# A change to a kernel

A Trainium2 kernel in Tile. Each change is traced through the code before it is run; then its result is given, and at the end why.

## The inputs

From the reference program:

~~~python
D_MODEL = 2048
BATCH = 1
SEQ = 512
DEPTH = 1
CHUNK = 64
M_HEADS = 4
M_HEAD_DIM = 256
M_WIDTH = M_HEADS * M_HEAD_DIM
CONV_WIDTH = 4
FORGET_BIAS_LO = 3.0
FORGET_BIAS_HI = 6.0
A_HEADS = 8
A_HEAD_DIM = 128
A_WIDTH = A_HEADS * A_HEAD_DIM
LEFT_CHUNKS = 8
BAND = (LEFT_CHUNKS + 1) * CHUNK
MAX_REL = 128
N_REL = MAX_REL + CHUNK
N_BRANCH = 2
IN_COLS = 5 * M_WIDTH + 2 * M_HEADS + 4 * A_WIDTH + N_BRANCH * D_MODEL
EPS = 1e-6
kernel_name = "hybrid_mlstm_chunkattn_gated_block"
_drawn_inputs = setup_inputs
def setup_inputs(seed: int = 0) -> dict:
    key = jax.random.key(seed)
    ks = jax.random.split(key, 16)
    f32 = jnp.float32
    nrm = lambda k, shape: jax.random.normal(k, shape, f32)
    forget_b = jnp.linspace(FORGET_BIAS_LO, FORGET_BIAS_HI, M_HEADS).astype(f32)
    b_if = jnp.concatenate([0.1 * nrm(ks[6], (DEPTH, M_HEADS)),
                            forget_b[None] + 0.1 * nrm(ks[7], (DEPTH, M_HEADS))], axis=-1)
    return {
        "x": nrm(ks[0], (BATCH, SEQ, D_MODEL)),
        "c": nrm(ks[1], (BATCH, D_MODEL)),
        "w_ada": 0.5 * D_MODEL ** -0.5 * nrm(ks[2], (DEPTH, D_MODEL, 3 * D_MODEL)),
        "b_ada": 0.02 * nrm(ks[3], (DEPTH, 3 * D_MODEL)),
        "norm_g": 1.0 + 0.02 * nrm(ks[4], (DEPTH, D_MODEL)),
        "w_in": D_MODEL ** -0.5 * nrm(ks[5], (DEPTH, D_MODEL, IN_COLS)),
        "b_if": b_if,
        "conv_w": CONV_WIDTH ** -0.5 * nrm(ks[8], (DEPTH, CONV_WIDTH, 2 * M_WIDTH)),
        "conv_b": 0.02 * nrm(ks[9], (DEPTH, 2 * M_WIDTH)),
        "mh_norm_g": 1.0 + 0.02 * nrm(ks[10], (DEPTH, M_WIDTH)),
        "rel_bias": 0.1 * nrm(ks[11], (DEPTH, A_HEADS, N_REL)),
        "w_proj_m": M_WIDTH ** -0.5 * nrm(ks[12], (DEPTH, M_WIDTH, D_MODEL)),
        "w_proj_a": A_WIDTH ** -0.5 * nrm(ks[13], (DEPTH, A_WIDTH, D_MODEL)),
        "w_out": D_MODEL ** -0.5 * nrm(ks[14], (DEPTH, D_MODEL, D_MODEL)),
        "final_norm_g": 1.0 + 0.02 * nrm(ks[15], (D_MODEL,)),
    }
def setup_inputs(seed=0):
    import zlib
    import numpy as np
    out = dict(_drawn_inputs(seed))
    spreads = {}
    factors = {'b_ada': 8.0,
     'norm_g': 8.0,
     'conv_w': 3.78,
     'conv_b': 8.0,
     'mh_norm_g': 8.0,
     'rel_bias': 8.0,
     'final_norm_g': 2.747}
    for name, (base, spread) in spreads.items():
        noise = np.random.default_rng([zlib.crc32(name.encode()), seed]).standard_normal(out[name].shape)
        drawn = base * np.exp(spread * noise) if base else spread * noise
        out[name] = __import__('jax').numpy.asarray(drawn.astype(out[name].dtype))
    for name, factor in factors.items():
        out[name] = (out[name] * factor).astype(out[name].dtype)
    return out
~~~

## The kernel

This version passes the check below.

~~~python
from contextlib import ExitStack
import numpy as np
import concourse.bass as bass
import concourse.tile as tile
from concourse import mybir
from concourse._compat import with_exitstack
F32 = mybir.dt.float32
F16 = mybir.dt.float16
BF16 = mybir.dt.bfloat16
I32 = mybir.dt.int32
U32 = mybir.dt.uint32
AF = mybir.ActivationFunctionType
ALU = mybir.AluOpType
AX = mybir.AxisListType
PSUM = bass.MemoryType.PSUM
P = 128
D = 2048
S = 512
KT = D // P
NT = S // P
M_H, M_DH, M_W = 4, 256, 1024
A_H, A_DH, A_W = 8, 128, 1024
CONV = 4
EPS = 1e-6
NEG = -1.0e30
OFF_MQ, OFF_MK, OFF_MV, OFF_MO, OFF_MZ = 0, 1024, 2048, 3072, 4096
OFF_GATE = 5120
OFF_AQ = 5128
OFF_AK, OFF_AV, OFF_AZ = OFF_AQ + 1024, OFF_AQ + 2048, OFF_AQ + 3072
OFF_GM = OFF_AQ + 4096
OFF_GA = OFF_GM + D
PRE = [("q", 0), ("k", 0), ("z", 0), ("q", 1), ("k", 1), ("z", 1), ("q", 2)]
NPRE = len(PRE)
A_OFF = {"q": OFF_AQ, "k": OFF_AK, "v": OFF_AV, "z": OFF_AZ}
M_OFF = {"mq": OFF_MQ, "mk": OFF_MK, "mv": OFF_MV, "mo": OFF_MO, "mz": OFF_MZ}
ATT = [("k", 2), ("q", 3), ("v", 0), ("z", 2), ("k", 3), ("v", 2), ("z", 3), ("q", 4), ("k", 4), ("z", 4),
       ("v", 4), ("q", 5), ("k", 5), ("z", 5), ("if", 0), ("q", 6), ("k", 6), ("z", 6), ("v", 6),
       ("q", 7), ("k", 7), ("z", 7)]
def plan():
    u = []
    for kind, h in ATT:
        u += [(kind, h, 0), (kind, h, 1)] if kind == "v" else [(kind, h, 0)]
    for h in range(M_H):
        for kind in ("mq", "mk", "mv", "mo", "mz"):
            u += [(kind, h, 0), (kind, h, 1)]
    for d in range(0, KT, 2):
        u += [("ga", d, 0), ("ga", d + 1, 0), ("pa", d, 0), ("gm", d, 0), ("gm", d + 1, 0), ("pm", d, 0)]
    for b in range(8):
        u += [("out", b, 0), ("out", b, 1)]
    return u
PAIRS = ("v", "mv", "out")
VC = M_DH + 2
@with_exitstack
def block_kernel(ctx: ExitStack, tc: tile.TileContext, A, out):
    nc = tc.nc
    V, ACT, PE = nc.vector, nc.scalar, nc.tensor
    const = ctx.enter_context(tc.tile_pool(name="const", bufs=1))
    big = ctx.enter_context(tc.tile_pool(name="big", bufs=1))
    stage = ctx.enter_context(tc.tile_pool(name="stage", bufs=6))
    wp = ctx.enter_context(tc.tile_pool(name="wp", bufs=5))
    tp = ctx.enter_context(tc.tile_pool(name="tp", bufs=5))
    small = ctx.enter_context(tc.tile_pool(name="small", bufs=4))
    paux = ctx.enter_context(tc.tile_pool(name="paux", bufs=1, space=PSUM))
    pmm = ctx.enter_context(tc.tile_pool(name="pmm", bufs=3, space=PSUM))
    pa = ctx.enter_context(tc.tile_pool(name="pa", bufs=4, space=PSUM))
    def load_const(name, shape, pool=None):
        t = (pool or const).tile(shape, F32, name=name)
        nc.sync.dma_start(t, A[name])
        return t
    def tmp(name):
        return tp.tile([P, S + 4], F32, tag="t", name=name)
    def bank(name):
        return pa.tile([P, S], F32, tag="pa", name=name)
    def mm_bank(name):
        return pmm.tile([P, S], F32, tag="mm", name=name)
    hsp = big.tile([P, 2, KT, S], F16, tag="A", name="hsp")
    B = big.tile([P, KT + 1, S], F32, tag="B", name="B")
    xT = B[:, 0:KT, :]
    cT = load_const("cT", [P, KT])
    for g in range(4):
        nc.sync.dma_start(xT[:, g * 4:(g + 1) * 4, :], A["xT"][:, g * 4:(g + 1) * 4, :])
    b_ada = load_const("b_ada", [P, 48])
    norm_g = load_const("norm_g", [P, KT])
    ones = const.tile([P, P], F32, name="ones")
    V.memset(ones, 1.0)
    onesb = const.tile([P, P], BF16, name="onesb")
    V.memset(onesb, 1.0)
    eps = const.tile([P, 1], F32, name="eps")
    V.memset(eps, EPS)
    junk = const.tile([P, 2048], BF16, name="junk")
    def times(a, col, imm, name, n=1):
        t = small.tile([P, n], F32, tag=f"tm{n}", name=f"tm_{name}", bufs=16)
        if col is None:
            V.tensor_scalar(t, a, imm, None, ALU.mult)
        else:
            V.tensor_scalar(t, a, col, imm, ALU.mult, ALU.mult)
        return t
    def tot_of(cols, name):
        tot = paux.tile([P, 512], F32, tag="aux", name=f"tot_{name}")
        for m, c in enumerate(cols):
            PE.matmul(tot[:, 0:1], lhsT=ones if c.dtype == F32 else onesb, rhs=c, start=(m == 0), stop=(m == len(cols) - 1))
        return tot
    def scale_of(tot, name, pool=None):
        pool = pool or small
        u = small.tile([P, 1], U32, tag="u", name=f"u_{name}")
        V.tensor_scalar(u, tot[:, 0:1].bitcast(U32), 24, None, ALU.logical_shift_right)
        kw = {} if pool is const else {"bufs": 12}
        sc = pool.tile([P, 1], F32, name=f"sc_{name}", **({} if pool is const else dict(tag="sc", **kw)))
        V.tensor_scalar(sc.bitcast(I32), u, -8388608.0, 204.0 * 8388608.0, ALU.mult, ALU.add)
        inv = pool.tile([P, 1], F32, name=f"inv_{name}", **({} if pool is const else dict(tag="inv", **kw)))
        V.tensor_scalar(inv.bitcast(I32), u, 8388608.0, 50.0 * 8388608.0, ALU.mult, ALU.add)
        return sc, inv
    def split(hi, lo, src, s_):
        ACT.activation(hi, src, AF.Copy, scale=s_)
        V.scalar_tensor_tensor(lo, src, s_, hi, ALU.mult, ALU.subtract)
    units = plan()
    NU = len(units)
    lead = [0] * NU
    for i, (kind, _, part) in enumerate(units):
        lead[i] = i - 1 if kind in PAIRS and part == 1 else i
    size = [KT * 8 if kind == "if" else 2048 for kind, _, _ in units]
    st, ssq, tots, scs, W = {}, {}, {}, {}, {}
    at = dict(dma=0, sq=0, tot=0, sc=0, sp=0)
    def pair_end(n):
        n = min(n, NU)
        return n + 1 if n < NU and lead[n] != n else n
    def do_dma(n):
        while at["dma"] < min(n, NU):
            i = at["dma"]
            st[i] = stage.tile([P, 2048], F32, tag="stage", name=f"st_{i}")
            nc.sync.dma_start(st[i][:, 0:size[i]], A["w_if"] if units[i][0] == "if" else A["w_u"][wu_index(i)])
            at["dma"] += 1
    def wu_index(i):
        return i - 1 if i > UIF else i
    UIF = units.index(("if", 0, 0))
    def do_squares(n):
        n = pair_end(n)
        do_dma(n)
        while at["sq"] < n:
            i = at["sq"]
            ssq[i] = small.tile([P, 1], BF16, tag="ssq", name=f"ssq_{i}", bufs=8)
            with nc.allow_low_precision(reason="only the exponent of the sum is used"):
                ACT.activation(junk[:, 0:size[i]], st[i][:, 0:size[i]], AF.Square, accum_out=ssq[i])
            at["sq"] += 1
    def do_tots():
        while at["tot"] < at["sq"]:
            i = at["tot"]
            n = 2 if i + 1 < NU and lead[i + 1] == i else 1
            do_scales()
            tots[i] = tot_of([ssq[i + m] for m in range(n)], f"w{i}")
            at["tot"] += n
    def do_scales():
        while at["sc"] < at["tot"]:
            i = at["sc"]
            scs[i] = scale_of(tots[i], f"w{i}")
            at["sc"] += 1
            if i + 1 < NU and lead[i + 1] == i:
                scs[i + 1] = scs[i]
                at["sc"] += 1
    def do_split(n):
        while at["sp"] < min(n, at["sc"]):
            i = at["sp"]
            w = wp.tile([P, 2, 2048], F16, tag="w", name=f"w_{i}")
            c = slice(0, size[i])
            split(w[:, 0, c], w[:, 1, c], st[i][:, c], scs[i][0])
            W[i] = w
            at["sp"] += 1
    att_pool = tc.tile_pool(name="att", bufs=1)
    att = att_pool.__enter__()
    sb, fac = {}, {("z", 0): 0.5, ("z", 1): 0.5}
    def qkz_tile(kind, name):
        return att.tile([P, S], F32, tag=kind, name=name, bufs=2 if kind == "k" else 3)
    sc_c = const.tile([P, KT], F32, name="silu_c")
    th_c = small.tile([P, KT], F32, tag="thc", name="th_c", bufs=1)
    ACT.activation(th_c, cT, AF.Tanh, scale=0.5)
    V.scalar_tensor_tensor(sc_c, th_c, 1.0, cT, ALU.add, ALU.mult)
    V.tensor_scalar(sc_c, sc_c, 0.5, None, ALU.mult)
    wpre, ac = {}, {}
    groups = [(k, k + 1) for k in range(0, KT - 2, 2)] + [(KT - 2,), (KT - 1,)]
    adas = {g: [] for g in range(len(groups))}
    def ada_load(g, n):
        ks = groups[g]
        total = 4 if len(ks) == 2 or ks[0] == KT - 1 else 2
        cols = 256 * len(ks)
        nj = KT // total
        for _ in range(n):
            m = len(adas[g])
            if m == total:
                return
            t = stage.tile([P, 2048], F32, tag="stage", name=f"ada_{g}_{m}")
            o = m * nj * cols
            if len(ks) == 2:
                nc.sync.dma_start(t[:, 0:nj * cols], A["w_ada2"][g][:, o:o + nj * cols])
            else:
                nc.sync.dma_start(t[:, 0:nj * cols], A["w_ada1"][ks[0] - KT + 2][:, o:o + nj * cols])
            adas[g].append((t, m * nj, nj, cols))
            if m == total - 1 and ks[0] % 2 == 0:
                wpre_load(ks[0])
    def wpre_load(k):
        w = wp.tile([P, 2, 2048], F16, tag="w", name=f"wpre_{k}").bitcast(F32).rearrange("p a b -> p (a b)")
        nc.sync.dma_start(w[:, 0:2 * NPRE * P], A["w_pre"][k // 2])
        wpre[k] = wpre[k + 1] = w
    def matvec(t, a, j0, nj, cols):
        for n in range(nj):
            j = j0 + n
            d, w = a[j % 2], t[:, n * cols:(n + 1) * cols]
            if j < 2:
                V.tensor_scalar(d, w, sc_c[:, j:j + 1], None, ALU.mult)
            else:
                V.scalar_tensor_tensor(d, w, sc_c[:, j:j + 1], d, ALU.mult, ALU.add)
            if j == KT - 1:
                V.tensor_tensor(a[0], a[0], a[1], ALU.add)
    def matvec_sum(a, cols, name):
        pm = paux.tile([P, 512], F32, tag="aux", name=f"pm_{name}")
        for v in range(cols // P):
            PE.matmul(pm[:, v:v + 1], lhsT=a[:, v * P:(v + 1) * P], rhs=ones[:, 0:1], start=True, stop=True)
        return pm
    def acc(g):
        for t, j0, nj, cols in adas[g]:
            if j0 == 0:
                ac[g] = [qkz_tile(x, f"ac_{g}_{x}")[:, 0:cols] for x in "qz"]
            matvec(t, ac[g], j0, nj, cols)
    modc = const.tile([P, KT, 2], F32, name="modc")
    ssq_h = const.tile([P, KT], F32, name="ssq_h")
    def mod(g):
        ks = groups[g]
        c = slice(ks[0], ks[-1] + 1)
        pm = matvec_sum(ac[g][0], 256 * len(ks), f"ada{g}")
        V.tensor_tensor(modc[:, c, :], pm[:, 0:2 * len(ks)].rearrange("p (k e) -> p k e", e=2),
                        b_ada[:, 2 * ks[0]:2 * ks[0] + 2 * len(ks)].rearrange("p (k e) -> p k e", e=2), ALU.add)
        for k in ks:
            V.scalar_tensor_tensor(modc[:, k, 0:1], modc[:, k, 0:1], 1.0, norm_g[:, k:k + 1], ALU.add, ALU.mult)
            ACT.activation(xT[:, k, :], xT[:, k, :], AF.Identity, scale=modc[:, k, 0:1], bias=modc[:, k, 1:2])
            ACT.activation(junk[:, 0:S], xT[:, k, :], AF.Square, accum_out=ssq_h[:, k:k + 1])
    ada_load(0, 4)
    ada_load(1, 2)
    sqs = qkz_tile("q", "sqs")
    for k in range(KT):
        if k == 0:
            ACT.activation(sqs, xT[:, k, :], AF.Square)
        else:
            sq = tmp(f"sq_{k}")[:, 0:S]
            ACT.activation(sq, xT[:, k, :], AF.Square)
            V.tensor_tensor(sqs, sqs, sq, ALU.add)
    pss = paux.tile([P, 512], F32, tag="aux", name="pss")
    PE.matmul(pss, lhsT=ones, rhs=sqs, start=True, stop=True)
    rstd = tmp("rstd")[:, 0:S]
    ACT.activation(rstd, pss, AF.Sqrt, scale=1.0 / D, bias=eps)
    V.reciprocal(rstd, rstd)
    for k in range(KT):
        (V if k < 2 else nc.gpsimd).tensor_tensor(xT[:, k, :], xT[:, k, :], rstd, ALU.mult)
    acc(0)
    accs = [mm_bank(f"pre_{i}") if i < 3 else bank(f"pre_{i}") for i in range(NPRE)]
    mod(0)
    def tiles(k, i0, i1):
        for i in range(i0, i1):
            o = (k % 2) * NPRE * P + i * P
            PE.matmul(accs[i], lhsT=wpre[k][:, o:o + P], rhs=xT[:, k, :], start=(k == 0), stop=(k == KT - 1))
    for g, ks in enumerate(groups[:-1]):
        ada_load(g + 1, 4)
        if g + 2 < len(groups):
            ada_load(g + 2, 2)
        acc(g + 1)
        for k in ks[:-1]:
            tiles(k, 0, NPRE)
        tiles(ks[-1], 0, 5)
        mod(g + 1)
        tiles(ks[-1], 5, NPRE)
    do_dma(3)
    ident = load_const("ident", [P, P])
    tri = load_const("tri", [P, P], att)
    low = load_const("low", [P, P], att)
    sel = load_const("sel", [M_H, M_H, P], att)
    mask4 = load_const("mask4", [P, P], att)
    conv_w = load_const("conv_w", [P, KT, CONV])
    conv_b = load_const("conv_b", [P, KT])
    mh_g = load_const("mh_g", [P, M_W // P])
    bif = load_const("bif", [P, NT, 8])
    do_dma(6)
    k = KT - 1
    tiles(k, 0, 3)
    hs = const.tile([P, 1], F32, name="hs")
    V.tensor_reduce(hs, ssq_h, AX.X, ALU.add)
    tot_h = tot_of([hs], "h")
    s_h, i_h = scale_of(tot_h, "h", const)
    do_squares(1)
    tiles(k, 3, 6)
    do_tots()
    tiles(k, 6, NPRE)
    do_scales()
    def pre_out(i):
        kind, h = PRE[i]
        t = qkz_tile(kind, f"{kind}{h}")
        if kind == "q":
            V.tensor_scalar(t, accs[i], A_DH ** -0.5, None, ALU.mult)
        elif kind == "k":
            ACT.activation(t, accs[i], AF.Copy)
        else:
            th = tmp(f"th_z{h}")[:, 0:S]
            ACT.activation(th, accs[i], AF.Tanh, scale=0.5)
            V.scalar_tensor_tensor(t, th, 1.0, accs[i], ALU.add, ALU.mult)
        sb[kind, h] = t
    def split_h(k0, k1):
        for k in range(k0, k1):
            split(hsp[:, 0, k, :], hsp[:, 1, k, :], xT[:, k, :], s_h)
    pre_out(0)
    split_h(0, 1)
    do_split(1)
    split_h(1, 8)
    do_squares(2)
    split_h(8, KT)
    h_hi, h_lo = hsp[:, 0], hsp[:, 1]
    def feat_mm(ps, w, xhi, xlo, nk, o=0, half=None):
        for k in range(nk):
            if half and k == nk // 2:
                half()
            hi, lo = w[:, 0, o + k * P:o + (k + 1) * P], w[:, 1, o + k * P:o + (k + 1) * P]
            PE.matmul(ps, lhsT=hi, rhs=xhi(k), start=(k == 0), stop=False)
            PE.matmul(ps, lhsT=hi, rhs=xlo(k), start=False, stop=False)
            PE.matmul(ps, lhsT=lo, rhs=xhi(k), start=False, stop=(k == nk - 1))
    def tok_step(ps, t, ws, x, k):
        w, c = ws[k // 8], slice((k % 8) * 256, (k % 8 + 1) * 256)
        ts = slice(t * P, (t + 1) * P)
        PE.matmul(ps, lhsT=x[:, 0, k, ts], rhs=w[:, 0, c], start=(k == 0), stop=False)
        PE.matmul(ps, lhsT=x[:, 0, k, ts], rhs=w[:, 1, c], start=False, stop=False)
        PE.matmul(ps, lhsT=x[:, 1, k, ts], rhs=w[:, 0, c], start=False, stop=(k == KT - 1))
    def tok_mm(ps, t, ws, x):
        for k in range(KT):
            tok_step(ps, t, ws, x, k)
    def xh(k):
        return h_hi[:, k, :]
    def xl(k):
        return h_lo[:, k, :]
    def yhi(o):
        return lambda k: B[:, o + k + 1, :].bitcast(F16)[:, 0:S]
    def ylo(o):
        return lambda k: B[:, o + k + 1, :].bitcast(F16)[:, S:2 * S]
    ssq_y = const.tile([P, 2, 8], F32, name="ssq_y")
    ssq_m = const.tile([P, KT], F32, name="ssq_m")
    gatec = const.tile([P, KT], F32, name="gatec")
    y_sc = {}
    lf = const.tile([P, NT, M_H], F32, name="lf")
    ig = const.tile([P, NT, M_H], F32, name="ig")
    gts = const.tile([P, NT, 8], F32, name="gts")
    ccol = const.tile([P, 10, M_H], F32, name="ccol")
    emc = const.tile([P, NT, M_H], F32, name="emc")
    P_, A_ = "P", "A"
    OFF = [0, 4, 7, 9]
    def attention():
        ROW = [0, 1, 3, 6]
        bias = {}
        def load_bias(h):
            if h < A_H:
                bias[h] = att.tile([P, S], F32, tag="bias", name=f"bias_{h}")
                nc.sync.dma_start(bias[h], A["bias"][h])
        load_bias(0)
        for h in range(A_H):
            if h == 6:
                yield from decays()
                yield P_
            while not (("q", h) in sb and ("k", h) in sb):
                yield P_
            q, k = sb["q", h], sb["k", h]
            ps = []
            for i in range(NT):
                n = (i + 1) * P
                p = bank(f"s_{h}_{i}")
                PE.matmul(p[:, 0:n], lhsT=q[:, i * P:(i + 1) * P], rhs=k[:, 0:n], start=True, stop=True)
                ps.append(p)
            yield A_
            s = att.tile([P, 10, P], F32, tag="wt", name=f"s_{h}")
            for i in range(NT):
                n = (i + 1) * P
                si = s[:, ROW[i]:ROW[i] + i + 1, :].rearrange("p a b -> p (a b)")
                V.tensor_tensor(si, ps[i][:, 0:n], bias[h][:, S - n:S], ALU.add)
                mx = small.tile([P, 1], F32, tag="mx", name=f"mx_{h}_{i}")
                V.tensor_reduce(mx, si, AX.X, ALU.max, negate=True)
                sm = small.tile([P, 1], F32, tag="sm", name=f"sm_{h}_{i}")
                ACT.activation(si, si, AF.Exp, bias=mx, accum_out=sm)
                V.reciprocal(sm, sm)
                V.tensor_scalar(si, si, sm, None, ALU.mult)
            load_bias(h + 1)
            yield P_
            pt = []
            for j in range(NT):
                p = pa.tile([P, NT, P], F32, tag="pa", name=f"pt_{h}_{j}")
                for i in range(j, NT):
                    PE.transpose(p[:, i - j, :], s[:, ROW[i] + j, :], ident)
                pt.append(p)
            yield A_
            pT = B[:, 4:7, :].rearrange("p a (b c) -> p (a b) c", c=P)
            for j in range(NT):
                d = pT[:, OFF[j]:OFF[j] + NT - j, :]
                if j % 2 == 0:
                    ACT.copy(d, pt[j][:, 0:NT - j, :])
                else:
                    V.tensor_copy(d, pt[j][:, 0:NT - j, :])
            yield P_
            while not (("v", h // 2) in sb and ("z", h) in sb):
                yield P_
            v, z = sb["v", h // 2], sb["z", h]
            vs = slice((h % 2) * A_DH, (h % 2 + 1) * A_DH)
            po = bank(f"o_{h}")
            for j in range(NT):
                PE.matmul(po[:, j * P:S], lhsT=v[:, j, vs], rhs=pT[:, OFF[j]:OFF[j] + NT - j, :],
                          start=(j == 0), stop=(j == NT - 1))
            yield A_
            y = B[:, 8 + h, :]
            V.scalar_tensor_tensor(y, po, fac["z", h], z, ALU.mult, ALU.mult)
            ACT.activation(junk[:, 0:S], y, AF.Square, accum_out=ssq_y[:, 1, h:h + 1])
            yield P_
    mz = {}
    pairs = [(j, i) for i in range(NT) for j in range(i)]
    acr = att.tile([M_H, S], F32, name="acr")
    def decays():
        while "if" not in sb:
            yield P_
        yield A_
        V.tensor_copy(ig, gts[:, :, 0:4])
        f = gts[:, :, 4:8]
        ab = small.tile([P, NT, M_H], F32, tag="ab", name="ab", bufs=1)
        ACT.activation(ab, f, AF.Abs)
        ACT.activation(ab, ab, AF.Exp, scale=-1.0)
        ACT.activation(ab, ab, AF.Ln, bias=1.0)
        V.scalar_tensor_tensor(lf, f, 0.0, ab, ALU.min, ALU.subtract)
        yield P_
        prs = []
        for name, src, rhs in (("lfr", lf, ident), ("igr", ig, ident), ("acr", lf, tri)):
            pr = bank(f"p_{name}")
            for t in range(NT):
                PE.matmul(pr[0:4, t * P:(t + 1) * P], lhsT=src[:, t, :], rhs=rhs, start=True, stop=True)
            prs.append(pr)
        pc = bank("p_cols")
        pcv = pc[:, 0:40].rearrange("p (n h) -> p n h", h=4)
        for n, (j, i) in enumerate(pairs):
            PE.matmul(pcv[:, n, :], lhsT=low, rhs=lf[:, j, :], start=True, stop=(i == j + 1))
            for m in range(j + 1, i):
                PE.matmul(pcv[:, n, :], lhsT=ones, rhs=lf[:, m, :], start=False, stop=(m == i - 1))
        for j in range(NT):
            PE.matmul(pcv[:, 6 + j, :], lhsT=tri, rhs=lf[:, j, :], start=True, stop=True)
        yield A_
        lfr, igr, mrow = (tmp(n)[0:M_H, 0:S] for n in ("lfr", "igr", "mrow"))
        for r, pr in zip((lfr, igr, acr), prs):
            V.tensor_copy(r, pr[0:4, :])
        V.tensor_tensor_scan(mrow, lfr, igr, 0.0, ALU.add, ALU.max)
        V.tensor_tensor(acr, acr, mrow, ALU.subtract)
        for n, (j, i) in enumerate(pairs):
            V.tensor_tensor(ccol[:, n, :], pcv[:, n, :], ig[:, j, :], ALU.add)
        V.tensor_tensor(ccol[:, 6:10, :], ig, pcv[:, 6:10, :], ALU.subtract)
        yield P_
        pm = bank("p_m")
        for i in range(NT):
            PE.transpose(pm[:, i * M_H:(i + 1) * M_H], mrow[:, i * P:(i + 1) * P], ident[0:M_H, 0:M_H])
        yield A_
        ACT.activation(emc, pm[:, 0:NT * M_H].rearrange("p (i h) -> p i h", h=M_H), AF.Exp, scale=-1.0)
    def mlstm():
        for h in range(M_H):
            yield P_
            pr = bank(f"pr{h}")
            PE.matmul(pr, lhsT=sel[:, h, :], rhs=acr, start=True, stop=True)
            yield A_
            wt = att.tile([P, 10, P], F32, tag="wt", name=f"wt{h}")
            dm = tmp(f"dm{h}")[:, 0:S].rearrange("p (i s) -> p i s", s=P)
            V.tensor_tensor(dm, pr.rearrange("p (i s) -> p i s", s=P), mask4[:, None, :].to_broadcast([P, NT, P]),
                            ALU.min)
            for n, (j, i) in enumerate(pairs):
                ACT.activation(wt[:, OFF[j] + i - j, :], pr[:, i * P:(i + 1) * P], AF.Exp,
                               bias=ccol[:, n, h:h + 1])
            for i in range(NT):
                ACT.activation(wt[:, OFF[i], :], dm[:, i, :], AF.Exp, bias=ccol[:, 6 + i, h:h + 1])
            while not (("mk", h, 1) in sb):
                yield A_
            yield P_
            kq = []
            for j in range(NT):
                n = (NT - j) * P
                ps = bank(f"kq{h}_{j}")
                for dt in range(2):
                    PE.matmul(ps[:, 0:n], lhsT=sb["mk", h, dt][:, j * P:(j + 1) * P], rhs=sb["mq", h, dt][:, j * P:S],
                              start=(dt == 0), stop=(dt == 1))
                kq.append(ps)
            yield A_
            for j in range(NT):
                n = (NT - j) * P
                sl = slice(OFF[j], OFF[j] + NT - j)
                V.scalar_tensor_tensor(wt[:, sl, :], kq[j][:, 0:n].rearrange("p (t s) -> p t s", s=P),
                                       1.0 / 64.0, wt[:, sl, :], ALU.mult, ALU.mult)
            while not (("mv", h) in sb):
                yield A_
            yield P_
            v = sb["mv", h]
            pn = [bank(f"pn{h}_{i}") for i in range(NT)]
            for i in range(NT):
                for j in range(i + 1):
                    PE.matmul(pn[i][:, 0:VC], lhsT=wt[:, OFF[j] + i - j, :], rhs=v[j // 2][:, j % 2, :],
                              start=(j == 0), stop=(j == i))
            yield A_
            dn = [small.tile([P, NT], F32, tag=f"dn{e}", name=f"dn{h}_{e}", bufs=2) for e in range(4)]
            for i in range(NT):
                V.tensor_copy(dn[0][:, i:i + 1], pn[i][:, M_DH:M_DH + 1])
            V.scalar_tensor_tensor(dn[1], dn[0], -1.0, emc[:, :, h], ALU.mult, ALU.max)
            V.tensor_tensor(dn[1], dn[1], dn[0], ALU.max)
            V.reciprocal(dn[1], dn[1])
            for i in range(NT):
                ACT.activation(junk[:, 0:M_DH], pn[i][:, 0:M_DH], AF.Square, scale=dn[1][:, i:i + 1],
                               accum_out=dn[2][:, i:i + 1])
            ACT.activation(dn[3], dn[2], AF.Sqrt, scale=1.0 / M_DH, bias=eps)
            V.reciprocal(dn[3], dn[3])
            V.tensor_tensor(dn[3], dn[3], dn[1], ALU.mult)
            hn = [tmp(f"hn{h}_{e}")[:, 0:S].rearrange("p (a b) -> p a b", b=M_DH) for e in range(2)]
            for i in range(NT):
                V.tensor_scalar(hn[i // 2][:, i % 2, :], pn[i][:, 0:M_DH], dn[3][:, i:i + 1], None, ALU.mult)
            yield P_
            ph = []
            for dt in range(2):
                p = bank(f"ph{h}_{dt}")
                for i in range(NT):
                    PE.transpose(p[:, i * P:(i + 1) * P], hn[i // 2][:, i % 2, dt * P:(dt + 1) * P], ident)
                ph.append(p)
            yield A_
            for dt in range(2):
                ACT.activation(B[:, 2 * h + dt, :], ph[dt], AF.Copy, scale=mh_g[:, 2 * h + dt:2 * h + dt + 1])
            mz[h] = True
            while not (("mz", h) in sb):
                yield A_
    def split_y(b):
        yield P_
        tot = None
        ys = small.tile([P, 1], F32, tag="ys", name=f"ys{b}", bufs=2)
        yield A_
        V.tensor_reduce(ys, ssq_y[:, b, :], AX.X, ALU.add)
        yield P_
        tot = tot_of([ys], f"y{b}")
        yield A_
        y_sc[b] = scale_of(tot, f"y{b}", const)
        for n, k in enumerate(range(7, -1, -1)):
            o = 8 * b + k
            split(yhi(o)(0), ylo(o)(0), B[:, o, :], y_sc[b][0])
            if n % 4 == 3:
                yield A_
        y_sc[b, "done"] = True
    def gates_of_w_ada():
        for g in range(4):
            a = None
            for j in range(0, KT, 4):
                t = stage.tile([P, 2048], F32, tag="stage", name=f"gst_{g}_{j}")
                nc.sync.dma_start(t, A["w_adag"][g][:, j * 512:(j + 4) * 512])
                yield A_
                yield A_
                if j == 0:
                    a = tmp(f"gac_{g}_0")[:, 0:S], tmp(f"gac_{g}_1")[:, 0:S]
                matvec(t, a, j, 4, 512)
            yield P_
            pm = matvec_sum(a[0], 512, f"g{g}")
            yield A_
            V.tensor_tensor(gatec[:, 4 * g:4 * g + 4], pm[:, 0:4], b_ada[:, 32 + 4 * g:36 + 4 * g], ALU.add)
    PSB = {}
    th_g = {}
    mt = {}
    gw = {}
    def gemm(i):
        kind, h, part = units[i]
        w = W[i]
        if kind in ("q", "k", "z", "mq", "mk", "mo", "mz", "ga", "gm"):
            PSB[i] = mm_bank(f"ps_{i}")
            feat_mm(PSB[i], w, xh, xl, KT, half=do_tots if i == 0 else None)
        elif kind in ("v", "mv"):
            ws = (W[lead[i]], W[lead[i] + 1])
            PSB[i] = mm_bank(f"ps_{i}")
            for n in range(2):
                tok_mm(PSB[i][:, n * 256:(n + 1) * 256], 2 * part + n, ws, hsp)
        elif kind == "if":
            PSB[i] = mm_bank(f"ps_{i}")
            for t in range(NT):
                for k in range(KT):
                    ps, ts = PSB[i][:, t * 8:(t + 1) * 8], slice(t * P, (t + 1) * P)
                    hi, lo = w[:, 0, k * 8:(k + 1) * 8], w[:, 1, k * 8:(k + 1) * 8]
                    PE.matmul(ps, lhsT=h_hi[:, k, ts], rhs=hi, start=(k == 0), stop=False)
                    PE.matmul(ps, lhsT=h_hi[:, k, ts], rhs=lo, start=False, stop=False)
                    PE.matmul(ps, lhsT=h_lo[:, k, ts], rhs=hi, start=False, stop=(k == KT - 1))
        elif kind in ("pa", "pm"):
            o = 8 if kind == "pa" else 0
            PSB[i] = [mm_bank(f"ps_{i}_{n}") for n in range(2)]
            for n in range(2):
                feat_mm(PSB[i][n], w, yhi(o), ylo(o), 8, o=n * 1024)
    def evac(i):
        kind, h, part = units[i]
        ps, inv = PSB.pop(i), scs[i][1]
        if kind in "qkz":
            t = qkz_tile(kind, f"{kind}{h}")
            if kind == "q":
                iwh = times(inv, i_h, 1.0, f"u{i}")
                V.tensor_scalar(t, ps, iwh, A_DH ** -0.5, ALU.mult, ALU.mult)
            elif kind == "k":
                iwh = times(inv, i_h, 1.0, f"u{i}")
                ACT.activation(t, ps, AF.Copy, scale=iwh)
            else:
                fac["z", h] = times(inv, i_h, 0.5, f"u{i}")
                th = tmp(f"th_z{h}")[:, 0:S]
                ACT.activation(th, ps, AF.Tanh, scale=fac["z", h])
                V.scalar_tensor_tensor(t, th, 1.0, ps, ALU.add, ALU.mult)
            sb[kind, h] = t
        elif kind == "v":
            iwh = times(inv, i_h, 1.0, f"u{i}")
            v = B[:, h % 4:h % 4 + 2, :].rearrange("p a (b c) -> p (a b) c", c=256)
            ACT.activation(B[:, h % 4 + part, :], ps, AF.Copy, scale=iwh)
            if part == 1:
                sb["v", h // 2] = v
        elif kind == "if":
            iwh = times(inv, i_h, 1.0, f"u{i}")
            V.scalar_tensor_tensor(gts, ps[:, 0:32].rearrange("p (t g) -> p t g", g=8), iwh, bif, ALU.mult, ALU.add)
            sb["if"] = True
        elif kind in ("mq", "mk"):
            iwh = times(inv, i_h, 1.0, f"u{i}")
            f_ = (0 if kind == "mq" else 8) + 2 * h + part
            u = tmp(f"u_{i}")
            V.memset(u[:, 0:3], 0.0)
            ACT.activation(u[:, 3:3 + S], ps, AF.Copy, scale=iwh)
            a = tmp(f"a_{i}")[:, 0:S]
            V.tensor_scalar(a, u[:, 0:S], conv_w[:, f_, 0:1], conv_b[:, f_:f_ + 1], ALU.mult, ALU.add)
            for tap in range(1, CONV):
                V.scalar_tensor_tensor(a, u[:, tap:tap + S], conv_w[:, f_, tap:tap + 1], a, ALU.mult, ALU.add)
            th = tmp(f"th_{i}")[:, 0:S]
            ACT.activation(th, a, AF.Tanh, scale=0.5)
            t = qkz_tile(kind[1], f"{kind}{h}_{part}")
            V.scalar_tensor_tensor(t, th, 1.0, a, ALU.add, ALU.mult)
            sb[kind, h, part] = t
        elif kind == "mv":
            iwh = times(inv, i_h, 1.0, f"u{i}")
            v = att.tile([P, 2, VC], F32, tag="qz"[part], name=f"mv{h}_{part}", bufs=3)
            nc.gpsimd.memset(v[:, :, M_DH:VC], 1.0)
            ACT.activation(v[:, :, 0:M_DH], ps.rearrange("p (a b) -> p a b", b=M_DH), AF.Copy, scale=iwh)
            mt["v", part] = v
            if part == 1:
                sb["mv", h] = mt["v", 0], mt["v", 1]
        elif kind == "mo":
            hz = times(inv, i_h, 0.5, f"u{i}")
            gw[part] = qkz_tile("z", f"mo{h}_{part}")
            ACT.activation(gw[part], ps, AF.Tanh, scale=hz)
        elif kind == "mz":
            hz = times(inv, i_h, 0.5, f"u{i}")
            th = tmp(f"th_{i}")[:, 0:S]
            ACT.activation(th, ps, AF.Tanh, scale=hz)
            V.scalar_tensor_tensor(th, th, 1.0, ps, ALU.add, ALU.mult)
            V.scalar_tensor_tensor(gw[part], gw[part], 1.0, th, ALU.add, ALU.mult)
            assert mz[h]
            y = B[:, 2 * h + part, :]
            V.scalar_tensor_tensor(y, y, times(hz, None, 0.5, f"gc{i}"), gw[part], ALU.mult, ALU.mult)
            if part == 1:
                sb["mz", h] = True
            ACT.activation(junk[:, 0:S], y, AF.Square, accum_out=ssq_y[:, 0, 2 * h + part:2 * h + part + 1])
        elif kind in ("ga", "gm"):
            t = tmp(f"thg_{i}")[:, 0:S]
            ACT.activation(t, ps, AF.Tanh, scale=times(inv, i_h, 0.5, f"u{i}"))
            th_g[kind, h] = t
        elif kind in ("pa", "pm"):
            b = 1 if kind == "pa" else 0
            cm = times(inv, y_sc[b][1], 0.5, f"u{i}")
            for n in range(2):
                t = th_g.pop(("g" + kind[1], h + n))
                V.scalar_tensor_tensor(t, t, 1.0, ps[n], ALU.add, ALU.mult)
                m = mt["m"][:, h + n, :]
                if b == 1:
                    V.tensor_scalar(m, t, cm, None, ALU.mult)
                else:
                    V.scalar_tensor_tensor(m, t, cm, m, ALU.mult, ALU.add)
                    ACT.activation(junk[:, 0:S], m, AF.Square, accum_out=ssq_m[:, h + n:h + n + 1])
    side = []
    def advance(phase):
        for e in list(side):
            if e[1] == phase:
                try:
                    e[1] = next(e[0])
                except StopIteration:
                    side.remove(e)
    def add(gen):
        side.append([gen, next(gen)])
    def heads():
        yield from attention()
        add_y = split_y(1)
        side.append([add_y, next(add_y)])
        yield from mlstm()
    FIRST_G = units.index(("ga", 0, 0))
    FIRST_O = units.index(("out", 0, 0))
    m_pool = None
    side.append([heads(), P_])
    for i in range(1, NPRE):
        pre_out(i)
    for i in range(FIRST_O):
        if i == FIRST_G + 1:
            att_pool.__exit__(None, None, None)
            m_pool = tc.tile_pool(name="mp", bufs=1)
            mt["m"] = m_pool.__enter__().tile([P, KT, S], F32, name="m32")
            add(split_y(0))
        if i == FIRST_G + 4:
            add(gates_of_w_ada())
        gemm(i)
        do_scales()
        if i > 0:
            evac(i - 1)
        advance(A_)
        do_dma(i + 6)
        if i == 0:
            do_split(2)
        do_squares(i + 5)
        do_split(i + 4)
        do_tots()
        advance(P_)
    assert not side, side
    evac(FIRST_O - 1)
    ms = const.tile([P, 1], F32, name="ms")
    V.tensor_reduce(ms, ssq_m, AX.X, ALU.add)
    do_scales()
    fb = B[:, 0:8, :].rearrange("p (a b) c -> p a (b c)", a=2)
    for g in range(4):
        pg = mm_bank(f"pgate{g}")
        for n in range(4):
            dg = tmp(f"dg{g}_{n}")[:, 0:P]
            V.tensor_scalar(dg, ident, gatec[:, 4 * g + n:4 * g + n + 1], None, ALU.mult)
            PE.matmul(pg[:, n * P:(n + 1) * P], lhsT=ones, rhs=dg, start=True, stop=True)
        V.tensor_copy(fb[:, 0, g * S:(g + 1) * S], pg)
    nc.sync.dma_start(fb[:, 1, :], A["fng"].partition_broadcast(P))
    tot_m = tot_of([ms], "m")
    s_m, i_m = scale_of(tot_m, "m", const)
    msp = big.tile([P, 2, KT, S], F16, tag="A", name="msp")
    for k in range(KT):
        split(msp[:, 0, k, :], msp[:, 1, k, :], mt["m"][:, k, :], s_m)
    m_pool.__exit__(None, None, None)
    fin = ctx.enter_context(tc.tile_pool(name="fin", bufs=1))
    xo = fin.tile([P, NT, D], F32, name="xo")
    for b in range(8):
        c = slice(b * 256, (b + 1) * 256)
        for t in range(NT):
            nc.sync.dma_start(xo[:, t, c], A["x"][t][:, c])
    ssq_o = const.tile([P, NT, 8], F32, name="ssq_o")
    iwm = {}
    def out_evac(t, b, ps):
        if b not in iwm:
            iwm[b] = times(scs[FIRST_O + 2 * b][1], i_m, 1.0, f"o{b}")
        c = slice(b * 256, (b + 1) * 256)
        tt = tmp(f"tt{t}_{b}")[:, 0:256]
        V.scalar_tensor_tensor(tt, ps[:, 0:256], iwm[b], fb[:, 0, c], ALU.mult, ALU.mult)
        V.tensor_tensor(xo[:, t, c], xo[:, t, c], tt, ALU.add)
        ACT.activation(junk[:, 0:256], xo[:, t, c], AF.Square, accum_out=ssq_o[:, t, b:b + 1])
        V.tensor_tensor(xo[:, t, c], xo[:, t, c], fb[:, 1, c], ALU.mult)
    pend = []
    for b in range(6):
        for part in range(2):
            i = FIRST_O + 2 * b + part
            ws = (W[FIRST_O + 2 * b], W[FIRST_O + 2 * b + 1])
            now = []
            if b == 0:
                if part == 0:
                    now = [(t, b, bank(f"po{t}_{b}")) for t in range(NT)]
                    for k in range(KT):
                        for t, _, ps in now:
                            tok_step(ps[:, 0:256], t, ws, msp, k)
            else:
                for t in (2 * part, 2 * part + 1):
                    ps = bank(f"po{t}_{b}")
                    tok_mm(ps[:, 0:256], t, ws, msp)
                    now.append((t, b, ps))
            do_scales()
            for e in pend:
                out_evac(*e)
            pend = now
            do_dma(i + 6)
            do_squares(i + 5)
            do_split(i + 4)
            do_tots()
    for e in pend:
        out_evac(*e)
    do_scales()
    do_split(NU)
    for t in range(NT):
        for b in (6, 7):
            ws = (W[FIRST_O + 2 * b], W[FIRST_O + 2 * b + 1])
            ps = bank(f"po{t}_{b}")
            tok_mm(ps[:, 0:256], t, ws, msp)
            out_evac(t, b, ps)
        r = small.tile([P, 1], F32, tag="r", name=f"r{t}")
        V.tensor_reduce(r, ssq_o[:, t, :], AX.X, ALU.add)
        ACT.activation(r, r, AF.Sqrt, scale=1.0 / D, bias=eps)
        V.reciprocal(r, r)
        for c in range(4):
            cs = slice(c * 512, (c + 1) * 512)
            if c % 2:
                ACT.activation(xo[:, t, cs], xo[:, t, cs], AF.Copy, scale=r)
            else:
                V.tensor_scalar(xo[:, t, cs], xo[:, t, cs], r, None, ALU.mult)
            nc.sync.dma_start(out[t][:, cs], xo[:, t, cs])
def _tiles(w, col, n):
    k = w.shape[0] // P
    return w[:, col:col + n].reshape(k, P, n).transpose(1, 0, 2).reshape(P, -1)
def _unit(i, w_in, kind, h, part):
    half = slice(part * D // 2, (part + 1) * D // 2)
    if kind == "v":
        return _tiles(w_in[half], OFF_AV + h * A_DH, 256)
    if kind == "mv":
        return _tiles(w_in[half], OFF_MV + h * M_DH, 256)
    if kind == "out":
        return _tiles(i["w_out"][0][half], h * 256, 256)
    if kind in ("pa", "pm"):
        w = i["w_proj_" + kind[1]][0]
        return np.concatenate([_tiles(w, d * P, P) for d in (h, h + 1)], 1)
    if kind in ("ga", "gm"):
        return _tiles(w_in, (OFF_GA if kind == "ga" else OFF_GM) + h * P, P)
    if kind in A_OFF:
        return _tiles(w_in, A_OFF[kind] + h * A_DH, P)
    return _tiles(w_in, M_OFF[kind] + h * M_DH + part * P, P)
def _layout(i):
    f = np.ascontiguousarray
    x, w_in, w_ada = i["x"][0], i["w_in"][0], i["w_ada"][0]
    a = {}
    a["x"] = f(x.reshape(NT, P, D))
    a["xT"] = f(x.T.reshape(KT, P, S).transpose(1, 0, 2))
    a["cT"] = f(i["c"][0].reshape(KT, P).T)
    pre = []
    for kind, h in PRE:
        o = A_OFF[kind] + h * A_DH
        pre += list(range(o, o + A_DH))
    wpre = w_in.reshape(8, 2, P, -1)[:, :, :, pre]
    a["w_pre"] = f(wpre.transpose(0, 2, 1, 3)).reshape(8, P, -1)
    a["w_u"] = np.stack([_unit(i, w_in, *u) for u in plan() if u[0] != "if"])
    a["w_if"] = f(w_in[:, OFF_GATE:OFF_GATE + 8].reshape(KT, P, 8).transpose(1, 0, 2)).reshape(P, -1)
    ada = w_ada.reshape(KT, P, 3, KT, P)
    ss = ada[:, :, 1::-1].transpose(3, 1, 0, 2, 4)
    a["w_ada2"] = f(ss[:KT - 2].reshape(-1, 2, P, KT, 256).transpose(0, 2, 3, 1, 4)).reshape(-1, P, KT * 512)
    a["w_ada1"] = f(ss[KT - 2:]).reshape(2, P, KT * 256)
    a["w_adag"] = f(ada[:, :, 2].reshape(KT, P, 4, 512).transpose(2, 1, 0, 3)).reshape(4, P, -1)
    bt = i["b_ada"][0].reshape(3, KT, P)
    a["b_ada"] = f(np.concatenate([np.stack([bt[1], bt[0]], 1).reshape(2 * KT, P), bt[2]], 0).T)
    a["norm_g"] = f(i["norm_g"][0].reshape(KT, P).T)
    cw = i["conv_w"][0]
    a["conv_w"] = f(cw.T.reshape(KT, P, CONV).transpose(1, 0, 2))
    a["conv_b"] = f(i["conv_b"][0].reshape(KT, P).T)
    a["mh_g"] = f(i["mh_norm_g"][0].reshape(M_W // P, P).T)
    a["bif"] = f(np.broadcast_to(i["b_if"][0], (P, NT, 8)))
    a["fng"] = f(i["final_norm_g"])
    q = np.arange(P)[:, None]
    m = np.arange(S)[None, :] - 384
    idx = np.clip(q - m, -63, 128) + 63
    bias = i["rel_bias"][0][:, idx]
    bias[:, (q < 64) & (m >= 64)] = NEG
    a["bias"] = f(bias)
    r = np.arange(P)
    a["ident"] = np.eye(P, dtype=np.float32)
    a["tri"] = (r[:, None] <= r[None, :]).astype(np.float32)
    a["low"] = (r[:, None] > r[None, :]).astype(np.float32)
    a["mask4"] = np.where(r[:, None] <= r[None, :], 3.0e38, NEG).astype(np.float32)
    a["sel"] = f(np.broadcast_to(np.eye(M_H, dtype=np.float32)[:, :, None], (M_H, M_H, P)))
    return a
def kernel(**inputs):
    import concourse.bacc as _bacc
    from concourse.bass_utils import run_bass_kernel_spmd as _run
    arrs = _layout({k: np.asarray(v) for k, v in inputs.items()})
    nc = _bacc.Bacc("TRN2", target_bir_lowering=False, num_devices=1)
    arrays, args = {}, {}
    for name, a in arrs.items():
        arrays[f"in_{name}"] = a
        args[name] = nc.dram_tensor(f"in_{name}", a.shape, mybir.dt.from_np(a.dtype), kind="ExternalInput").ap()
    o = nc.dram_tensor("out_0", (NT, P, D), F32, kind="ExternalOutput").ap()
    with tile.TileContext(nc) as tc:
        block_kernel(tc, args, o)
    r = _run(nc, [arrays], core_ids=[0])
    return r.results[0]["out_0"].reshape(1, S, D)
~~~

## The check

Each version is built for the chip and then run in the instruction-level simulator with its race detector on. The run must end, and the outputs must be finite and agree with the reference within bounds. A version can fail by a data race, a semaphore race, a deadlock, NaN or inf, wrong values, a read of memory that it has not written, or a refusal by the build. The simulator fills memory that was never written with NaN and refuses most reads of bytes that still belong to an earlier tile. Tile gives a tile its slot at its first write; tiles of one tag take their slots in the order in which the code first writes them, while other ready work may be reordered; a deadlock over slots is found when the kernel is built.

## Change 1, to the kernel above

~~~diff
--- before.py
+++ after.py
@@ -176,7 +176,8 @@
     V.scalar_tensor_tensor(sc_c, th_c, 1.0, cT, ALU.add, ALU.mult)
     V.tensor_scalar(sc_c, sc_c, 0.5, None, ALU.mult)
     wpre, ac = {}, {}
-    groups = [(k, k + 1) for k in range(0, KT - 2, 2)] + [(KT - 2,), (KT - 1,)]
+    groups = [(0,), (1,)] + [(k, k + 1) for k in range(2, KT - 2, 2)] + [(KT - 2,), (KT - 1,)]
+    single = [g[0] for g in groups if len(g) == 1]
     adas = {g: [] for g in range(len(groups))}
     def ada_load(g, n):
         ks = groups[g]
@@ -190,9 +191,9 @@
             t = stage.tile([P, 2048], F32, tag="stage", name=f"ada_{g}_{m}")
             o = m * nj * cols
             if len(ks) == 2:
-                nc.sync.dma_start(t[:, 0:nj * cols], A["w_ada2"][g][:, o:o + nj * cols])
+                nc.sync.dma_start(t[:, 0:nj * cols], A["w_ada2"][ks[0] // 2 - 1][:, o:o + nj * cols])
             else:
-                nc.sync.dma_start(t[:, 0:nj * cols], A["w_ada1"][ks[0] - KT + 2][:, o:o + nj * cols])
+                nc.sync.dma_start(t[:, 0:nj * cols], A["w_ada1"][single.index(ks[0])][:, o:o + nj * cols])
             adas[g].append((t, m * nj, nj, cols))
             if m == total - 1 and ks[0] % 2 == 0:
                 wpre_load(ks[0])
@@ -233,17 +234,20 @@
             ACT.activation(xT[:, k, :], xT[:, k, :], AF.Identity, scale=modc[:, k, 0:1], bias=modc[:, k, 1:2])
             ACT.activation(junk[:, 0:S], xT[:, k, :], AF.Square, accum_out=ssq_h[:, k:k + 1])
     ada_load(0, 4)
-    ada_load(1, 2)
-    sqs = qkz_tile("q", "sqs")
+    ada_load(1, 4)
+    ada_load(2, 2)
+    sqs = [qkz_tile("q", "sqs0"), qkz_tile("z", "sqs1")]
     for k in range(KT):
-        if k == 0:
-            ACT.activation(sqs, xT[:, k, :], AF.Square)
+        if k < 2:
+            ACT.activation(sqs[k], xT[:, k, :], AF.Square)
         else:
             sq = tmp(f"sq_{k}")[:, 0:S]
             ACT.activation(sq, xT[:, k, :], AF.Square)
-            V.tensor_tensor(sqs, sqs, sq, ALU.add)
+            d = 1 if k in (4, 7, 10, 13) else 0
+            (nc.gpsimd if d else V).tensor_tensor(sqs[d], sqs[d], sq, ALU.add)
     pss = paux.tile([P, 512], F32, tag="aux", name="pss")
-    PE.matmul(pss, lhsT=ones, rhs=sqs, start=True, stop=True)
+    for d in range(2):
+        PE.matmul(pss, lhsT=ones, rhs=sqs[d], start=(d == 0), stop=(d == 1))
     rstd = tmp("rstd")[:, 0:S]
     ACT.activation(rstd, pss, AF.Sqrt, scale=1.0 / D, bias=eps)
     V.reciprocal(rstd, rstd)
@@ -256,16 +260,25 @@
         for i in range(i0, i1):
             o = (k % 2) * NPRE * P + i * P
             PE.matmul(accs[i], lhsT=wpre[k][:, o:o + P], rhs=xT[:, k, :], start=(k == 0), stop=(k == KT - 1))
+    last = len(groups) - 1
     for g, ks in enumerate(groups[:-1]):
+        if g + 1 == last:
+            do_dma(1)
         ada_load(g + 1, 4)
-        if g + 2 < len(groups):
+        if g + 2 < last:
             ada_load(g + 2, 2)
         acc(g + 1)
+        if g + 1 == last:
+            do_squares(1)
         for k in ks[:-1]:
             tiles(k, 0, NPRE)
-        tiles(ks[-1], 0, 5)
+        tiles(ks[-1], 0, 4)
+        if g + 1 == last:
+            do_tots()
+            do_scales()
+            do_split(1)
         mod(g + 1)
-        tiles(ks[-1], 5, NPRE)
+        tiles(ks[-1], 4, NPRE)
     do_dma(3)
     ident = load_const("ident", [P, P])
     tri = load_const("tri", [P, P], att)
@@ -278,13 +291,13 @@
     bif = load_const("bif", [P, NT, 8])
     do_dma(6)
     k = KT - 1
-    tiles(k, 0, 3)
+    tiles(k, 0, 2)
     hs = const.tile([P, 1], F32, name="hs")
     V.tensor_reduce(hs, ssq_h, AX.X, ALU.add)
     tot_h = tot_of([hs], "h")
     s_h, i_h = scale_of(tot_h, "h", const)
-    do_squares(1)
-    tiles(k, 3, 6)
+    do_squares(2)
+    tiles(k, 2, 6)
     do_tots()
     tiles(k, 6, NPRE)
     do_scales()
@@ -302,13 +315,14 @@
         sb[kind, h] = t
     def split_h(k0, k1):
         for k in range(k0, k1):
-            split(hsp[:, 0, k, :], hsp[:, 1, k, :], xT[:, k, :], s_h)
+            if k < 13:
+                split(hsp[:, 0, k, :], hsp[:, 1, k, :], xT[:, k, :], s_h)
+            else:
+                nc.gpsimd.tensor_scalar(xT[:, k, :], xT[:, k, :], s_h, None, ALU.mult)
+                ACT.activation(hsp[:, 0, k, :], xT[:, k, :], AF.Copy)
+                nc.gpsimd.tensor_tensor(hsp[:, 1, k, :], xT[:, k, :], hsp[:, 0, k, :], ALU.subtract)
     pre_out(0)
-    split_h(0, 1)
-    do_split(1)
-    split_h(1, 8)
-    do_squares(2)
-    split_h(8, KT)
+    split_h(0, KT)
     h_hi, h_lo = hsp[:, 0], hsp[:, 1]
     def feat_mm(ps, w, xhi, xlo, nk, o=0, half=None):
         for k in range(nk):
@@ -825,8 +839,8 @@
     a["w_if"] = f(w_in[:, OFF_GATE:OFF_GATE + 8].reshape(KT, P, 8).transpose(1, 0, 2)).reshape(P, -1)
     ada = w_ada.reshape(KT, P, 3, KT, P)
     ss = ada[:, :, 1::-1].transpose(3, 1, 0, 2, 4)
-    a["w_ada2"] = f(ss[:KT - 2].reshape(-1, 2, P, KT, 256).transpose(0, 2, 3, 1, 4)).reshape(-1, P, KT * 512)
-    a["w_ada1"] = f(ss[KT - 2:]).reshape(2, P, KT * 256)
+    a["w_ada2"] = f(ss[2:KT - 2].reshape(-1, 2, P, KT, 256).transpose(0, 2, 3, 1, 4)).reshape(-1, P, KT * 512)
+    a["w_ada1"] = f(ss[[0, 1, KT - 2, KT - 1]]).reshape(4, P, KT * 256)
     a["w_adag"] = f(ada[:, :, 2].reshape(KT, P, 4, 512).transpose(2, 1, 0, 3)).reshape(4, P, -1)
     bt = i["b_ada"][0].reshape(3, KT, P)
     a["b_ada"] = f(np.concatenate([np.stack([bt[1], bt[0]], 1).reshape(2 * KT, P), bt[2]], 0).T)
@@ -860,7 +874,7 @@
         arrays[f"in_{name}"] = a
         args[name] = nc.dram_tensor(f"in_{name}", a.shape, mybir.dt.from_np(a.dtype), kind="ExternalInput").ap()
     o = nc.dram_tensor("out_0", (NT, P, D), F32, kind="ExternalOutput").ap()
-    with tile.TileContext(nc) as tc:
+    with tile.TileContext(nc, linearize=True) as tc:
         block_kernel(tc, args, o)
     r = _run(nc, [arrays], core_ids=[0])
     return r.results[0]["out_0"].reshape(1, S, D)
~~~

### Trace

1. The diff, hunk by hunk.
 - `groups`: k=0 and k=1 become single groups. `single` is added.
 - `ada_load`: new row indices into `w_ada2` and `w_ada1`.
 - Preload: `ada_load(1, 4)` and `ada_load(2, 2)`. The sum of squares is split over `sqs[0]` (tag q) and `sqs[1]` (tag z), with two accumulating matmuls into `pss`.
 - Group loop: unit 0's DMA, squares, total, scale and split move into the last trip. The `tiles` cut moves from 5 to 4.
 - Tail: cuts at 2 and 6, and `do_squares(2)`.
 - `split_h`: k=13..15 go through GpSimd.
 - `_layout`: array rows follow the new groups.
 - `TileContext(nc, linearize=True)`: the instruction order.

2. Groups and rows. The list is (0),(1),(2,3),...,(12,13),(14),(15), ten entries, so `last` is 9. `w_ada2` is built from `ss[2:14]`, six pairs. `ks[0] // 2 - 1` gives 0 for k=2 and 5 for k=12. `w_ada1` holds rows 0, 1, 14, 15, and `single.index` gives 0, 1, 2, 3. Single groups have cols 256; `total` is 2 (nj 8, 2048 columns), or 4 for k=15 (nj 4, 1024 columns). All fit the stage tile. The indices close.

3. Stage slots, six. Preload: 2 + 2 + 2 = 6. At g=0, `ada_load(2, 2)` needs two slots, and `acc(0)` has already read group 0's. At g=1, group 3's first two follow `acc(1)`. At g=6, group 8's two come after `acc(6)`. At g=8, `do_dma(1)` and four tiles of group 9 make five, with groups 7 and 8 consumed. Later `do_dma(3)` and `do_dma(6)` write st1 to st5, after `acc(9)`. This fits.

4. `wpre_load` runs for even first k when a group is complete: k=0 at preload, k=2 at g=0, k=14 at g=6. `wpre[1]` and `wpre[15]` are set together with 0 and 14. `w_0` is the ninth w tile of five slots; wpre_6 was consumed long before. Every accumulator i receives k=0..15 once: 0..3 then 4..6 in the loop, and 0..1, 2..5, 6 for k=15. No hole.

5. Squares. `sqs[0]` begins at k=0 on ScalarE and `sqs[1]` at k=1. k=4,7,10,13 go to GpSimd, the rest to VectorE. `pss` has `start` at d=0 and `stop` at d=1. All sixteen are counted once, both tiles are SBUF, and GpSimd touches no PSUM. The three q and three z slots hold them beside ac_0 and ac_1.

6. Does the early work on unit 0 read anything unwritten? `do_squares(1)` writes `ssq[0]`, `do_tots` writes tots[0], `do_scales` makes scs[0], and `do_split(1)` reads st0 and scs[0]. Then `mod(9)` takes the single aux bank after tots[0] has been read. In the tail, `tot_h` is read by `scale_of`, then tots[1] is written, then `do_scales` gives scs[1]. At i=0 the half-way `do_tots` finds tot 2 equal to sq 2 and does nothing, while `do_split(2)` has scs[1]. Sound.

7. `split_h` at k=13..15: `xT` is scaled in place on GpSimd by the `[P,1]` `s_h`, hi is a fp16 copy, lo is the fp32 difference rounded to fp16. The values match the old form. The last other readers of those rows, `tiles(15)` and the squares, precede it in the code, and Tile's dependency tracking orders the engines; the Trainium skill's warning that consecutive Pool instructions are no barrier between Q7 cores concerns crossing partitions, and here each core stays on its own.

8. `linearize=True`. By its name it holds the instructions to the order written. The question is whether any tile needs a slot, in that order, before the previous owner's last read. Attention is paced: k3 (unit 5) is evacuated at i=6, while head 1's scores are issued at i=5. Temporaries: at most two `thg` and two `gac` of five. Stage with `gates_of_w_ada`: two unsplit units, one gst, one new load. These close.

9. The aux bank has `bufs=1`. In the main loop the order is `gemm(i)`, `do_scales()`, `evac`, `advance(A_)`, ..., `do_tots()`, `advance(P_)`. `do_tots` ends with its newest total unread; its reader is `do_scales()` in trip i+1. `gates_of_w_ada` is added at `FIRST_G + 4`; each j takes two trips, so j=12's matvec is at FIRST_G+11, and `matvec_sum` runs in that trip's `advance(P_)`. That trip squares unit FIRST_G+15, a single unit, so a total is written and left pending. Then `pm_g0` wants the same slot.

10. Can the two be reconciled? `pm_g0`'s first write needs the release of the pending total. That release needs `scale_of`, written later, after `gemm(FIRST_G+12)`. Under free scheduling, the VectorE scale is ready and can be moved ahead. Under a single strict order, the write cannot be emitted before its slot is free, and the read that frees it cannot be emitted before the write: a cycle, found at build. If the flag binds only each engine's own order, VectorE reaches the scale without needing `pm_g0`, and there is no cycle. The printed lines do not define the flag.

11. Weighing. Indices, slots, values and new engine operands close. The one open place is the aux slot with written order imposed: `do_tots()` then `matvec_sum`, with `do_scales()` only in the next trip. Under the plain reading of the flag this is met on every build, so a slot deadlock is the likeliest failure; under a per-engine reading the version would pass.

Verdict before the run: it deadlocks (chance of passing: 45 in 100).

### Result

The version deadlocked.

~~~text
DeadlockException: Deadlock detected!
Tile tot_y1_4218 (needed by I-4219, InstMatmult from kernel.py::101) is waiting for a slot of tag 'aux' of pool 'paux' (bufs=1); all of that tag's slots are held by tot_w35_4204.
If the tiles on a line above must be live at the same time, raise bufs= for their tag or give some of them another tag.
  line 877, in kernel: with tile.TileContext(nc, linearize=True) as tc:
~~~

## Trying a fix

Steps 9 and 10 found this cycle at `pm_g0`; the message shows it earlier, at `split_y(1)`: `tot_y1` wants the one `aux` slot of the unread `tot_w35`. `linearize=True` set it off. Each generator's `aux` write, `split_y` and `gates_of_w_ada`, needs `do_scales()` before it.

~~~diff
--- before.py
+++ after.py
@@ -545,4 +545,5 @@
         V.tensor_reduce(ys, ssq_y[:, b, :], AX.X, ALU.add)
         yield P_
+        do_scales()
         tot = tot_of([ys], f"y{b}")
         yield A_
@@ -566,4 +567,5 @@
                 matvec(t, a, j, 4, 512)
             yield P_
+            do_scales()
             pm = matvec_sum(a[0], 512, f"g{g}")
             yield A_
~~~

The pending total is read before `tot_y1`, `tot_y0` or any `pm_g` is written, and each of those is read in the next `advance(A_)`, before the next `do_tots()`. The next trip's `do_scales()` then finds nothing to do. About seven scales are live against 12 slots. The risk is a later slot cycle under written order that the first one hid; recounts of the `mm`, `pa`, `t`, `stage` and `w` tags close. Chance of passing: 88 in 100.

The patched version passed the check.

The run confirms that both added lines build and pass together under `linearize=True`; neither was tested alone, and the patched version was not run on a chip. The patch cures the fault: the pending total is read before the generator writes its `aux` tile. It moves that read ahead of `gemm(i + 1)` in the written order, at six writes: `tot_y1`, `tot_y0` and the four `pm_g`. No further place needs mending; `tot_m` already follows a `do_scales()`.

## Why change 1 failed

The rule that decides the case: with one slot and the written order imposed, the last read of the old tile must be written before the first write of the new one. The single slot and the late reader are in the code; that the flag imposes the order across engines rests on the message and on the pass with the reads moved forward. Before the change a plain `TileContext(nc)` protected these lines, since ready work could be reordered and the scale could run first.

On a chip. The build stops while the instructions are being ordered, so no program exists and nothing reaches a chip.

The trace in hindsight. Steps 9 and 10 decided it: a pending `aux` total, read only in the next trip, under imposed written order. The pair was a later one.

- Step 9, "`pm_g0` wants the same slot": that would come at FIRST_G + 11 = 77, but the code reaches the pair of the message at trip 31.
- Step 11, "The one open place ... then `matvec_sum`": `split_y(1)` and `split_y(0)` also call `tot_of` inside `advance(P_)`; the second falls in trip FIRST_G + 2 = 68.

The result settles the doubt in step 10: the flag does bind slot allocation across engines. Step 10 rightly left both readings open, since the flag's meaning is not printed; step 11's choice between them was a guess. The clash at trip 77 was never reached on its own; the patched version keeps the flag and reads the pending total before that write too.

To carry over. When a change makes the builder keep the written order, check for each tag of n slots that, in that order, no more than n of its tiles are live at once, from first write to last use; with one slot, the last use of every tile must be written before the first write of the next tile. Include generators that resume between a producer and its deferred reader.
